# A change to a kernel

A Trainium2 kernel in raw Bass. Each change is traced through the code before it is run; then its result is given, and at the end why.

## The inputs

From the reference program:

~~~python
D_MODEL = 2048
BATCH = 1
SEQ = 256
DEPTH = 2
N_MIXERS = 2
N_ATTN_LAYERS = (DEPTH + 1) // 2
N_REC_LAYERS = DEPTH // 2
N_HEADS = 16
HEAD_DIM = D_MODEL // N_HEADS
MOBA_BLOCK = 256
MOBA_TOPK = 3
Q_CHUNK = 32
NUM_BUCKETS = 32
MAX_DISTANCE = 4096
D_RNN = D_MODEL
N_GATE_BLOCKS = 16
GATE_BLOCK = D_RNN // N_GATE_BLOCKS
CONV_WIDTH = 4
LRU_C = 8.0
D_FF = 4 * D_MODEL
EPS = 1e-6
kernel_name = "moba_rglru_interleaved_trunk"
_drawn_inputs = setup_inputs
def setup_inputs(seed: int = 0) -> dict:
    key = jax.random.key(seed)
    ks = jax.random.split(key, 20)
    f32 = jnp.float32
    nrm = lambda k, shape, s: jax.random.normal(k, shape, f32) * s
    u = jax.random.uniform(ks[13], (N_REC_LAYERS, D_RNN), f32, 0.9, 0.999)
    a0 = u ** (1.0 / LRU_C)
    lam = jnp.log(a0) - jnp.log1p(-a0)
    return {
        "x": nrm(ks[0], (BATCH, SEQ, D_MODEL), 1.0),
        "rel_bias": nrm(ks[1], (NUM_BUCKETS, N_HEADS), 0.5),
        "mix_norm": 1.0 + nrm(ks[2], (DEPTH, D_MODEL), 0.02),
        "mlp_norm": 1.0 + nrm(ks[3], (DEPTH, D_MODEL), 0.02),
        "final_norm": 1.0 + nrm(ks[4], (D_MODEL,), 0.02),
        "attn_w_qkv": nrm(ks[5], (N_ATTN_LAYERS, D_MODEL, 3 * N_HEADS * HEAD_DIM), D_MODEL ** -0.5),
        "attn_w_o": nrm(ks[6], (N_ATTN_LAYERS, N_HEADS * HEAD_DIM, D_MODEL), D_MODEL ** -0.5),
        "rec_w_in": nrm(ks[7], (N_REC_LAYERS, D_MODEL, 2 * D_RNN), D_MODEL ** -0.5),
        "rec_conv_w": nrm(ks[8], (N_REC_LAYERS, CONV_WIDTH, D_RNN), CONV_WIDTH ** -0.5),
        "rec_conv_b": nrm(ks[9], (N_REC_LAYERS, D_RNN), 0.01),
        "rec_w_rg": nrm(ks[10], (N_REC_LAYERS, N_GATE_BLOCKS, GATE_BLOCK, GATE_BLOCK), GATE_BLOCK ** -0.5),
        "rec_b_rg": nrm(ks[11], (N_REC_LAYERS, D_RNN), 0.01),
        "rec_w_ig": nrm(ks[12], (N_REC_LAYERS, N_GATE_BLOCKS, GATE_BLOCK, GATE_BLOCK), GATE_BLOCK ** -0.5),
        "rec_b_ig": nrm(ks[14], (N_REC_LAYERS, D_RNN), 0.01),
        "rec_lambda": lam,
        "rec_w_out": nrm(ks[15], (N_REC_LAYERS, D_RNN, D_MODEL), D_RNN ** -0.5),
        "mlp_w1": nrm(ks[16], (DEPTH, D_MODEL, D_FF), D_MODEL ** -0.5),
        "mlp_w2": nrm(ks[17], (DEPTH, D_FF, D_MODEL), D_FF ** -0.5),
    }
def setup_inputs(seed=0):
    import zlib
    import numpy as np
    out = dict(_drawn_inputs(seed))
    spreads = {}
    factors = {'mix_norm': 3.576,
     'final_norm': 23.732,
     'rec_conv_b': 19.404,
     'rec_b_rg': 169.377,
     'rec_b_ig': 31.142,
     'mlp_norm': 5.136}
    for name, (base, spread) in spreads.items():
        noise = np.random.default_rng([zlib.crc32(name.encode()), seed]).standard_normal(out[name].shape)
        drawn = base * np.exp(spread * noise) if base else spread * noise
        out[name] = __import__('jax').numpy.asarray(drawn.astype(out[name].dtype))
    for name, factor in factors.items():
        out[name] = (out[name] * factor).astype(out[name].dtype)
    return out
~~~

## The kernel

This version passes the check below. Parts that the changes do not touch are left out, as marked.

~~~python
import math
from contextlib import ExitStack
import numpy as np
import concourse.bass as bass
from concourse import mybir
P = 128
SEQ, D, HEADS, HD, DFF = 256, 2048, 16, 128, 8192
TT = SEQ // P
NB = 512
KT = D // P
UNITS = D // NB
PIECE_KT = 2
# ... lines 13 to 17 left out
AHEAD = 3
QUARTERS = DFF // D
# ... lines 20 to 22 left out
SCALE = HD ** -0.5
# ... lines 24 to 27 left out
(V_MIX0, V_MIX1, V_MLP0, V_MLP1, V_CB, V_BR, V_BI, V_LAM, V_W0) = range(9)
# ... lines 29 to 39 left out
def count_uses():
    read, fulls = [0] * 8, [0] * 8
    uses = {}
    def part(keys, iterations=1):
        here, here_full = [0] * 8, [0] * 8
        for key, bank, accumulator in keys:
            uses[key] = [bank, read[bank] + here[bank], 0, fulls[bank] + here_full[bank], 0]
            here[bank] += 1
            here_full[bank] += not accumulator
        for key, bank, _ in keys:
            if iterations > 1:
                uses[key][2], uses[key][4] = here[bank], here_full[bank]
        for b in range(8):
            read[b] += here[b] * iterations
            fulls[b] += here_full[b] * iterations
# ... lines 55 to 58 left out
    def x_blocks(name):
        return [((name, r), 4 + r % 4, False) for r in range(KT // 2)]
# ... lines 61 to 63 left out
    def residual(name, extra):
# ... lines 65 to 67 left out
        return keys + [((name, "xT", r), 6 + r % 2, False) for r in range(KT // 2)]
    def mlp(name):
# ... lines 70 to 72 left out
        for u in range(UNITS):
            keys += acc((name, "w2", u), 2 * (u % 2))
        return keys
    def qkv(name, attn):
        return acc((name, "q"), 0) + acc((name, "k"), 2) + attn + acc((name, "v"), 4) + \
            pair((name, "qT"), 6) + pair((name, "kT"), 6)
    def rec(tail):
        return acc(("gate" + tail,), 2) + pair(("xrT" + tail,), 4) + \
            [(("ri" + tail, c), b, False) for c, b in enumerate((6, 7, 4, 5))] + pair(("gT" + tail,), 6)
    part([(("vecs", 0), 0, False), (("vecs", 1), 1, False)] + x_blocks("x0"))
    part(qkv("qkv0", []))
    part(qkv("qkv", attention("attn")), HEADS // GH - 1)
    part(residual("o", attention("attn3")))
    part(mlp("mlp0"), QUARTERS)
    part(x_blocks("x1") + acc(("xr0",), 0))
    part(rec("") + acc(("xr",), 0), UNITS - 1)
    part(rec("3") + residual("out", []))
    part(mlp("mlp1"), QUARTERS)
    return uses
USES = count_uses()
PARTS = [("qkv0", 3, 1), ("qkv", 3, HEADS // GH - 1), ("o", UNITS, 1), ("mlp0", 2 * UNITS, QUARTERS),
         ("xr0", 1, 1), ("rec", 2, UNITS - 1), ("gate3", 1, 1), ("out", UNITS, 1),
         ("mlp1", 2 * UNITS, QUARTERS)]
# ... lines 96 to 100 left out
SPLIT0 = {"x0": (0, 0), "attn": (8, 2), "attn3": (14, 0), "o": (16, 0), "mlp0": (24, 8), "x1": (56, 0),
          "": (64, 1), "3": (67, 0), "out": (68, 0), "mlp1": (76, 8)}
SQUARED0 = {"mlp0": (0, 4), "mlp1": (16, 4)}
# ... lines 104 to 116 left out
REC_STEPS = {
# ... lines 118 to 127 left out
def trunk(nc, x, rel_bias, mix_norm, mlp_norm, final_norm, attn_w_qkv, attn_w_o, rec_w_in, rec_conv_w,
# ... lines 129 to 135 left out
    def sem(name):
        return ctx.enter_context(nc.semaphore(name))
    xs = sb("xs", [P, TT, D])
    xT_hi, xT_lo = (sb(f"xT_{w}", [P, KT, SEQ], f32r) for w in ("hi", "lo"))
    hT_hi, hT_lo = (sb(f"hT_{w}", [P, KT, SEQ], f32r) for w in ("hi", "lo"))
    raw = sb("raw", [P, RAW_SLOTS, CHUNK_KT, NB])
    w_hi, w_lo = (sb(f"w_{w}", [P, HL_SLOTS, PIECE_KT, NB], f32r) for w in ("hi", "lo"))
    nat = sb("nat", [P, 2, TT, NB])
    junk = sb("junk", [P, NB], bf16)
    ident = sb("ident", [P, P])
    vecs = sb("vecs", [P, NVEC, KT])
    gvec = sb("gvec", [P, NVEC - GV0, GH])
    poly = sb("poly", [P, 5, KT])
# ... lines 149 to 156 left out
    rows96 = sb("rows96", [96, 2, P])
# ... lines 158 to 162 left out
    qT, kT, V = tile_of(0, GH, SEQ), tile_of(1024, GH, SEQ), tile_of(2048, TT, NB)
# ... lines 164 to 169 left out
    gate_w = tile_of(8208, 2 * GH, P)
    gain = tile_of(0, D)
    bank = [ctx.enter_context(nc.psum_tensor(f"bank{b}", [P, NB], f32)) for b in range(8)]
    bank_full = [sem(f"bank_full{b}") for b in range(8)]
    bank_read = [sem(f"bank_read{b}") for b in range(8)]
    dist_dram = nc.dram_tensor("dist_dram", (HEADS, P, 384), f32, kind="Internal").ap()
# ... lines 176 to 182 stand in the diff
    dist_stored = sem("dist_stored")
    bias_loaded = sem("bias_loaded")
    raw_full = [sem(f"raw_full{s}") for s in range(RAW_SLOTS)]
    hi_split = sem("hi_split")
    lo_split = sem("lo_split")
    used = sem("used")
# ... lines 189 to 197 left out
    vecs_ready = sem("vecs_ready")
# ... lines 199 to 218 left out
    def of(key):
        return bank[USES[key][0]]
# ... lines 221 to 223 left out
    def taken(eng, key, i=0):
        b, n, step, _, _ = USES[key]
        eng.wait_ge(bank_read[b], number((n + 1, step), i))
# ... lines 227 to 230 left out
    def piece_no(part, j, i, more=0):
        return number((PIECE0[part] + j + more, PER_LOOP[part]), i)
    def fills(ins, key):
        ins.then_inc(bank_full[USES[key][0]], 1)
    def reads(ins, key):
        ins.then_inc(bank_read[USES[key][0]], 1)
    class Order:
# ... lines 238 to 246 left out
        def link(self, ins):
            self.n += 1
            ins.then_inc(self.done, 1)
            self.eng.wait_ge(self.done, number((self.base + self.n, self.step), self.i))
    block = ctx.enter_context(nc.Block())
    @block.sync
    def _(sp):
        def chunk(part, j, i, src):
            c = PIECE0[part] // 2 + j
            if c >= RAW_SLOTS:
                sp.wait_ge(lo_split, piece_no(part, 2 * j, i, 2 - 2 * RAW_SLOTS))
            sp.dma_start(raw[:, c % RAW_SLOTS, :, :], src).then_inc(raw_full[c % RAW_SLOTS], 16)
        def unit(part, u, i, w, col, q=None, between=None):
            w = w.rearrange("(q c k p) n -> q c p k n", c=CPU_, k=CHUNK_KT, p=P)
            for c in range(CPU_):
                chunk(part, u * CPU_ + c, i, w[0 if q is None else q, c, :, :, bass.ds(col, NB)])
                if between:
                    between(c)
        def load_x(b):
            sp.dma_start(xs[:, :, b * NB:(b + 1) * NB], x_rows[:, :, b * NB:(b + 1) * NB])\
              .then_inc(x_loaded[b], 16)
        def projection_loads(part, w):
            for t in range(0, UNITS * PPU, 2):
# ... lines 270 to 279 stand in the diff
        projection_loads("o", attn_w_o[0])
        def mlp_loads(part, layer):
            with sp.Fori(0, QUARTERS) as i:
                for u in range(UNITS):
                    unit(part, u, i, mlp_w1[layer], i * D + u * NB)
                for u in range(UNITS):
                    unit(part, UNITS + u, i, mlp_w2[layer], u * NB, q=i)
        mlp_loads("mlp0", 0)
        unit("xr0", 0, 0, rec_w_in[0], 0)
        with sp.Fori(0, UNITS - 1) as i:
            unit("rec", 0, i, rec_w_in[0], i * NB + D)
            unit("rec", 1, i, rec_w_in[0], i * NB + NB)
        unit("gate3", 0, 0, rec_w_in[0], D + (UNITS - 1) * NB)
        projection_loads("out", rec_w_out[0])
        mlp_loads("mlp1", 1)
        for b in (3, 0, 2, 1):
            sp.wait_ge(y_out[b], 1)
            sp.dma_start(out_rows[:, :, b * NB:(b + 1) * NB], xs[:, :, b * NB:(b + 1) * NB])\
              .then_inc(stored, 16)
        sp.wait_ge(stored, 16 * UNITS)
    @block.gpsimd
    def _(pool):
        order = Order(pool, pool_order)
        order.link(pool.memset(ident[:, :], 0.0))
        pool.affine_select(out=ident[:, :], in_=ident[:, :], compare_op=ALU.not_equal, fill=1.0, base=0,
                           pattern=[[-1, P]], channel_multiplier=1).then_inc(ident_ready, 1)
        pool.wait_ge(rb_loaded, 16)
        pool.memset(by_dist[:, SEQ:384], MASKED)
        for b, first, end in bucket_runs():
            last = pool.tensor_copy(by_dist[:, SEQ - end:SEQ - first],
                                    rbT[:, b:b + 1].to_broadcast([HEADS, end - first]))
# ... lines 311 to 327 left out
        pool.dma_start(gain, bass.AP(final_norm.tensor, 0, [[0, P], [1, D]])).then_inc(gain_loaded, 16)
    @block.scalar
    def _(act):
        order = Order(act, act_order)
        def split_hi(part, j, i):
            p = PIECE0[part] + j
            if part == "mlp1" and isinstance(i, int) and j >= PER_LOOP[part]:
                return
            c = p // 2
            if p % 2 == 0:
                act.wait_ge(raw_full[c % RAW_SLOTS],
                            number((16 * (c // RAW_SLOTS + 1), 2 * PER_LOOP[part]), i))
            if p >= HL_SLOTS:
                act.wait_ge(used, piece_no(part, j, i, 1 - HL_SLOTS))
            k = p % 2 * PIECE_KT
            act.activation(w_hi[:, p % HL_SLOTS, :, :], raw[:, c % RAW_SLOTS, k:k + PIECE_KT, :], ACT.Copy)\
               .then_inc(hi_split, 1)
        def evacuate(part, u, key, norm, i, to):
            act.wait_ge(used, piece_no(part, (u + 1) * PPU, i))
            act.wait_ge(rstd_ready, norm + 1)
            for t in range(TT):
                reads(act.activation(to[:, t, :], of((*key, t))[:, :], ACT.Copy,
                                     scale=rstd[:, norm, t:t + 1]), (*key, t))
        def hi_gained(key, r, vec, i=0):
            full(act, key, i)
            for kk in range(2):
                k = 2 * r + kk
                last = act.activation(xT_hi[:, k, :], of(key)[:, kk * SEQ:(kk + 1) * SEQ], ACT.Copy,
                                      scale=vecs[:, vec, k:k + 1])
            last.then_inc(hi_taken, 1)
        def sum_squares(norm, b):
            for t in range(TT):
                n = (norm * UNITS + b) * TT + t
                if n:
                    act.wait_ge(sums_ready, n)
                act.activation(junk[:, :], xs[:, t, b * NB:(b + 1) * NB], ACT.Square,
                               accum_out=sums[:, norm, t, b:b + 1]).then_inc(sums_ready, 1)
        def root_mean(norm):
# ... lines 366 to 393 stand in the diff
            for step in steps:
                what, h = step[0], int(step[1])
                if what == "E":
                    act.wait_ge(logits_ready, number((HEAD0[name][0] + h + 1, HEAD0[name][1]), i))
                    for t, (a, b) in enumerate(((0, P), (P, 384))):
# ... lines 399 to 401 left out
                if what == "C":
                    full(act, (name, "PT", h), i)
                    reads(act.activation(probsT[:, h, :], of((name, "PT", h))[:, 0:384], ACT.Copy),
                          (name, "PT", h))
                if what == "A":
# ... lines 407 to 409 left out
                    act.activation(hT_hi[:, bass.ds(g * GH + 2 * h, 2), :],
                                   of(key)[:, :].rearrange("p (a b) -> p a b", a=2), ACT.Copy)\
                       .then_inc(hi_taken, 1)
        def qkv_part(part, i):
            for t in range(3 * PPU):
                split_hi(part, t + AHEAD, i)
                if part == "qkv0":
                    start_steps(t)
                else:
                    attention_steps(LOOP_STEPS["act"].get(t, []), "attn", i)
# ... lines 420 to 425 left out
        qkv_part("qkv0", 0)
        with act.Fori(0, HEADS // GH - 1) as i:
            qkv_part("qkv", i)
        def after_block(name, u, norm, vec):
            for r in (2 * u, 2 * u + 1):
                hi_gained((name, "xT", r), r, vec)
            sum_squares(norm, u)
        def projection(name, norm, vec, steps):
            for t in range(UNITS * PPU):
                split_hi(name, t + AHEAD, 0)
                steps(t)
                if t - 3 in DONE:
                    after_block(name, DONE.index(t - 3), norm, vec)
            after_block(name, UNITS - 1, norm, vec)
            root_mean(norm)
        projection("o", 1, V_MLP0, lambda t: attention_steps(TAIL_STEPS["act"].get(t, []), "attn3", 0))
        def mlp_quarter(part, i, norm_after, final):
            for t in range(2 * UNITS * PPU):
                split_hi(part, t + AHEAD, i)
                u, k = divmod(t, PPU)
                if k == PPU - 1 and u < UNITS:
                    taken(act, (part, "w1", u, 1), i)
                    act.activation(nat[:, u % 2, :, :], nat[:, u % 2, :, :], ACT.Square).then_inc(squared, 1)
                if k == 2 and 1 <= u <= UNITS:
                    for r in range(2):
                        key = (part, "hT", u - 1, r)
                        full(act, key, i)
                        act.activation(hT_hi[:, 4 * (u - 1) + 2 * r:4 * (u - 1) + 2 * r + 2, :],
                                       of(key)[:, :].rearrange("p (a b) -> p a b", a=2), ACT.Copy)\
                           .then_inc(hi_taken, 1)
                if final and k == 1 and u > UNITS:
                    taken(act, (part, "w2", u - 1 - UNITS, 1), i)
                    sum_squares(norm_after, u - 1 - UNITS)
        def mlp(part, norm_after):
            with act.Fori(0, QUARTERS - 1) as i:
# ... lines 461 to 474 stand in the diff
                evacuate("xr0", 0, ("xr0",), 2, 0, nat[:, 0, :, :])
        def gv(vec, c):
            return gvec[:, vec - GV0, c:c + 1]
        def rec_steps(steps, tail, i):
            for step in steps:
                if step == "pad":
                    for r in range(2):
                        full(act, ("xrT" + tail, r), i)
                        reads(act.activation(xpad[:, 2 * r:2 * r + 2, PAD:],
                                             of(("xrT" + tail, r))[:, :].rearrange("p (a b) -> p a b", a=2),
                                             ACT.Copy), ("xrT" + tail, r))
                if step == "tanh_r":
                    for c in range(GH):
                        full(act, ("ri" + tail, c), i)
                        last = act.activation(t_r[:, c, :], of(("ri" + tail, c))[:, 0:SEQ], ACT.Tanh,
                                              scale=0.5, bias=gv(V_BR, c))
                    order.link(last)
                if step == "tanh_i":
                    for c in range(GH):
                        reads(act.activation(t_i[:, c, :], of(("ri" + tail, c))[:, SEQ:2 * SEQ], ACT.Tanh,
                                             scale=0.5, bias=gv(V_BI, c)), ("ri" + tail, c))
# ... lines 496 to 511 left out
                if step == "g_copy":
                    for r in range(2):
                        full(act, ("gT" + tail, r), i)
                        act.activation(g_t[:, 2 * r:2 * r + 2, :],
                                       of(("gT" + tail, r))[:, :].rearrange("p (a b) -> p a b", a=2), ACT.Copy)
                if step == "g_square":
                    for r in range(2):
                        reads(act.activation(g_2[:, 2 * r:2 * r + 2, :],
                                             of(("gT" + tail, r))[:, :].rearrange("p (a b) -> p a b", a=2),
# ... lines 521 to 524 left out
                if step == "y_hi":
                    act.wait_ge(y_ready, number((GROUP0[tail][0] + 1, GROUP0[tail][1]), i))
                    g = UNITS - 1 if tail else i
                    act.activation(hT_hi[:, bass.ds(g * GH, GH), :], g_t[:, :, :], ACT.Copy)\
                       .then_inc(hi_taken, 1)
        with act.Fori(0, UNITS - 1) as i:
# ... lines 531 to 539 stand in the diff
            rec_steps(REC_STEPS["act"].get(t, []), "3", 0)
        projection("out", 3, V_MLP1, lambda t: rec_steps(REC_STEPS["act"].get(t + PPU, []), "3", 0))
        mlp("mlp1", 4)
        act.activation(poly[:, 0, 0:1], eps[:, :], ACT.Sqrt)
        taken(act, ("mlp1", "w2", UNITS - 1, 1), QUARTERS - 1)
        sum_squares(4, UNITS - 1)
        root_mean(4)
        act.wait_ge(rstd_ready, 5)
        act.wait_ge(gained, UNITS - 1)
        for b in (0, 1):
            for t in range(TT):
                last = act.activation(xs[:, t, b * NB:(b + 1) * NB], xs[:, t, b * NB:(b + 1) * NB], ACT.Copy,
# ... lines 552 to 554 left out
    def _(dve):
        order = Order(dve, dve_order)
        def split_lo(part, j, i):
            p = PIECE0[part] + j
            if part == "mlp1" and isinstance(i, int) and j >= PER_LOOP[part]:
                return
            k = p % 2 * PIECE_KT
            dve.wait_ge(hi_split, piece_no(part, j, i, 1))
            dve.tensor_tensor(w_lo[:, p % HL_SLOTS, :, :], raw[:, p // 2 % RAW_SLOTS, k:k + PIECE_KT, :],
                              w_hi[:, p % HL_SLOTS, :, :].bitcast(f32), ALU.subtract).then_inc(lo_split, 1)
        def lo_gained(key, r, vec, split, i=0):
            dve.wait_ge(hi_taken, split + 1)
            for kk in range(2):
                k = 2 * r + kk
                last = dve.scalar_tensor_tensor(xT_lo[:, k, :], of(key)[:, kk * SEQ:(kk + 1) * SEQ],
                                                vecs[:, vec, k:k + 1], xT_hi[:, k, :].bitcast(f32),
                                                ALU.mult, ALU.subtract)
            reads(last, key)
        def lo_plain(key, k, split, i):
            dve.wait_ge(hi_taken, split)
            reads(dve.tensor_tensor(hT_lo[:, k, :], of(key)[:, :].rearrange("p (a b) -> p a b", a=2),
# ... lines 576 to 578 left out
            dve.reduce_sum(ssum[:, norm, :], sums[:, norm, :, :], AX.X).then_inc(ssum_ready, 1)
            dve.wait_ge(rms_ready, norm + 1)
            dve.reciprocal(rstd[:, norm, :], rms[:, norm, :]).then_inc(rstd_ready, 1)
        def add_to_x(part, pieces, key, b, i):
            dve.wait_ge(used, piece_no(part, pieces, i))
            for t in range(TT):
# ... lines 585 to 614 stand in the diff
                order.link(dve.tensor_scalar(z, e, 2.0, None, ALU.add))
                order.link(dve.reciprocal(p, z))
                order.link(dve.tensor_tensor(z, e, p, ALU.mult))
                order.link(dve.tensor_tensor(z2, z, z, ALU.mult))
                order.link(dve.tensor_scalar(p, z2, 1.0 / 17, None, ALU.mult))
                for n in range(7, 0, -1):
                    order.link(dve.scalar_tensor_tensor(p, p, 1.0 / (2 * n + 1), z2, ALU.add, ALU.mult))
                order.link(dve.scalar_tensor_tensor(p, p, 1.0, z, ALU.add, ALU.mult))
                order.link(dve.tensor_scalar(low, lam, 0.0, 2.0, ALU.min, ALU.mult))
                order.link(dve.scalar_tensor_tensor(vecs[:, V_L2, :], p, -4.0, low, ALU.mult, ALU.add))
                order.link(dve.tensor_scalar(vecs[:, V_L4, :], vecs[:, V_L2, :], 2.0, None, ALU.mult))
        def attention_steps(steps, name, i):
            split = SPLIT0[name]
            g = i if name == "attn" else HEADS // GH - 1
            for step in steps:
                what, h = step[0], int(step[1])
                parts = ((0, P), (P, 384))
                if what == "L":
                    key = (name, "S", h)
                    full(dve, key, i)
                    dve.scalar_tensor_tensor(probs[:, h, 0:P], of(key)[:, 0:P], SCALE,
                                             bias[:, g * GH + h, P:SEQ], ALU.mult, ALU.add)
                    ins = dve.scalar_tensor_tensor(probs[:, h, P:384], of(key)[:, P:384], SCALE,
                                                   bias[:, g * GH + h, :], ALU.mult, ALU.add)
                    reads(ins, key)
                    taken(dve, key, i)
# ... lines 641 to 644 left out
                if what == "N":
                    dve.wait_ge(exp_done, number((HEAD0[name][0] + h + 1, HEAD0[name][1]), i))
                    order.link(dve.reciprocal(stat[:, 2, h, :], stat[:, 1, h, :]))
                    for t, (a, b) in enumerate(parts):
                        last = dve.tensor_scalar(probs[:, h, a:b], probs[:, h, a:b], stat[:, 2, h, t:t + 1],
                                                 None, ALU.mult)
# ... lines 651 to 654 left out
        def copy_heads(key, to, i):
            for r in range(2):
                full(dve, (*key, r), i)
                reads(dve.tensor_copy(to[:, 2 * r:2 * r + 2, :],
                                      of((*key, r))[:, :].rearrange("p (a b) -> p a b", a=2)), (*key, r))
        def qkv_part(part, i):
            for t in range(3 * PPU):
                split_lo(part, t + AHEAD, i)
                if part == "qkv0":
                    start_steps(t)
                else:
                    attention_steps(LOOP_STEPS["dve"].get(t, []), "attn", i)
# ... lines 667 to 670 left out
        qkv_part("qkv0", 0)
        dve.wait_ge(bias_loaded, 16)
        with dve.Fori(0, HEADS // GH - 1) as i:
            order.enter(GH, i)
            qkv_part("qkv", i)
            order.leave(HEADS // GH - 1)
        def projection(name, norm, vec, steps):
            for t in range(UNITS * PPU):
                split_lo(name, t + AHEAD, 0)
                steps(t)
                if t - 3 in DONE:
                    u = DONE.index(t - 3)
                    for r in (2 * u, 2 * u + 1):
                        lo_gained((name, "xT", r), r, vec, SPLIT0[name][0] + r)
# ... lines 685 to 687 left out
            for r in (KT // 2 - 2, KT // 2 - 1):
                lo_gained((name, "xT", r), r, vec, SPLIT0[name][0] + r)
            inverse_rms(norm)
        projection("o", 1, V_MLP0, lambda t: attention_steps(TAIL_STEPS["dve"].get(t, []), "attn3", 0))
        def mlp_quarter(part, norm, i, final=False):
            for t in range(2 * UNITS * PPU):
                split_lo(part, t + AHEAD, i)
                u, k = divmod(t, PPU)
                if k == 2 and 1 <= u <= UNITS:
                    for r in range(2):
                        n = 2 * (u - 1) + r
                        lo_plain((part, "hT", u - 1, r), slice(2 * n, 2 * n + 2),
                                 number((SPLIT0[part][0] + n + 1, SPLIT0[part][1]), i), i)
                if k == PPU - 1 and u < UNITS:
                    dve.wait_ge(used, piece_no(part, (u + 1) * PPU, i))
                    dve.wait_ge(rstd_ready, norm + 1)
                    for b in range(TT):
                        key = (part, "w1", u, b)
                        reads(dve.tensor_scalar(nat[:, u % 2, b, :], of(key)[:, :], rstd[:, norm, b:b + 1],
                                                0.0, ALU.mult, ALU.max), key)
                if k == PPU - 1 and u >= UNITS:
                    add_to_x(part, t + 1, (part, "w2", u - UNITS), u - UNITS, i)
                if final and k == 3 and u > UNITS:
# ... lines 711 to 713 left out
                    for n in range(TT):
                        last = dve.tensor_tensor(xs[:, n, b * NB:(b + 1) * NB], xs[:, n, b * NB:(b + 1) * NB],
                                                 gain[:, b * NB:(b + 1) * NB], ALU.mult)
                    last.then_inc(gained, 1)
        def mlp(part, norm):
            with dve.Fori(0, QUARTERS - 1) as i:
# ... lines 720 to 735 stand in the diff
            return gvec[:, vec - GV0, c:c + 1]
        def rec_steps(steps, tail, i):
            g = UNITS - 1 if tail else i
            n = GROUP0[tail]
            for step in steps:
                if step == "conv0":
                    order.link(dve.tensor_copy(gvec[:, :, :], vecs[:, GV0:NVEC, bass.ds(g * GH, GH)]))
                    taken(dve, ("xrT" + tail, 1), i)
                    for c in range(GH):
                        last = dve.tensor_scalar(xc[:, c, :], xpad[:, c, PAD:], gv(V_W0 + PAD, c), gv(V_CB, c),
                                                 ALU.mult, ALU.add)
                    order.link(last)
                if step in ("conv1", "conv2", "conv3"):
                    j = PAD - int(step[4])
                    for c in range(GH):
                        last = dve.scalar_tensor_tensor(xc[:, c, :], xpad[:, c, j:j + SEQ], gv(V_W0 + j, c),
                                                        xc[:, c, :], ALU.mult, ALU.add)
                    if j:
                        order.link(last)
                    else:
                        last.then_inc(conv_done, 1)
                if step == "u":
                    taken(dve, ("ri" + tail, GH - 1), i)
                    order.link(dve.scalar_tensor_tensor(t_i[:, :, :], t_i[:, :, :], 1.0, xc[:, :, :],
                                                        ALU.add, ALU.mult))
                if step == "a":
                    dve.wait_ge(root_done, number((n[0] + 1, n[1]), i))
                    order.link(dve.scalar_tensor_tensor(t_r[:, :, :], e_a[:, :, :], 1.0, t_r[:, :, :],
                                                        ALU.add, ALU.mult))
                    order.link(dve.tensor_scalar(t_r[:, :, :], t_r[:, :, :], 1.0, None, ALU.add))
                if step == "b":
                    order.link(dve.scalar_tensor_tensor(e_a[:, :, :], e_a[:, :, :], 1.0, root[:, :, :],
                                                        ALU.add, ALU.mult))
                    order.link(dve.tensor_tensor(e_a[:, :, :], e_a[:, :, :], t_i[:, :, :], ALU.mult))
                if step == "scan":
                    for c in range(GH):
                        last = dve.tensor_tensor_scan(root[:, c, :], t_r[:, c, :], e_a[:, c, :], 0.0,
                                                      ALU.mult, ALU.add)
                    order.link(last)
                if step == "g_poly":
                    taken(dve, ("gT" + tail, 1), i)
                    dve.scalar_tensor_tensor(g_2[:, :, :], g_2[:, :, :], 1.0, g_t[:, :, :], ALU.add, ALU.mult)\
                       .then_inc(g_poly_done, 1)
                if step == "gelu":
                    dve.wait_ge(g_tanh_done, number((n[0] + 1, n[1]), i))
                    order.link(dve.scalar_tensor_tensor(g_t[:, :, :], g_2[:, :, :], 1.0, g_t[:, :, :],
                                                        ALU.add, ALU.mult))
                if step == "y":
                    dve.scalar_tensor_tensor(g_t[:, :, :], root[:, :, :], 0.25, g_t[:, :, :],
                                             ALU.mult, ALU.mult).then_inc(y_ready, 1)
                if step == "y_lo":
                    dve.wait_ge(hi_taken, number((SPLIT0[tail][0] + 1, SPLIT0[tail][1]), i))
# ... lines 788 to 790 left out
        with dve.Fori(0, UNITS - 1) as i:
# ... lines 792 to 795 left out
            order.leave(UNITS - 1)
        for t in range(PPU):
            split_lo("gate3", t + AHEAD, 0)
            rec_steps(REC_STEPS["dve"].get(t, []), "3", 0)
        projection("out", 3, V_MLP1, lambda t: rec_steps(REC_STEPS["dve"].get(t + PPU, []), "3", 0))
# ... lines 801 to 804 left out
        for t in range(TT):
            last = dve.scalar_tensor_tensor(xs[:, t, b * NB:], xs[:, t, b * NB:], rstd[:, 4, t:t + 1],
                                            gain[:, b * NB:], ALU.mult, ALU.mult)
        last.then_inc(y_out[b], 1)
        dve.wait_ge(gained, UNITS - 1)
        for t in range(TT):
            last = dve.tensor_scalar(xs[:, t, 2 * NB:3 * NB], xs[:, t, 2 * NB:3 * NB], rstd[:, 4, t:t + 1],
                                     None, ALU.mult)
        last.then_inc(y_out[2], 1)
    @block.tensor
    def _(pe):
        def piece(part, j, i, key, lhs, before=None, k0=None):
# ... lines 817 to 824 left out
            for kk in range(PIECE_KT):
                k = k0 * PIECE_KT + kk
                wh, wl = w_hi[:, p % HL_SLOTS, kk, :], w_lo[:, p % HL_SLOTS, kk, :]
                for t in range(TT):
                    o, rows = of((*key, t))[:, :], slice(t * P, (t + 1) * P)
                    pe.matmul(o, hi[:, k, rows], wh, start=k == 0, stop=False)
                    pe.matmul(o, hi[:, k, rows], wl, start=False, stop=False)
                    last = pe.matmul(o, lo[:, k, rows], wh, start=False, stop=k == KT - 1)
            last.then_inc(used, 1)
        def x_block(key, r):
            free(pe, key)
            for kk in range(2):
                for t in range(TT):
                    k = 2 * r + kk
                    last = pe.transpose(of(key)[:, kk * SEQ + t * P:kk * SEQ + (t + 1) * P],
                                        xs[:, t, k * P:(k + 1) * P], ident[:, :])
            fills(last, key)
        def nat_block(key, slot, i):
            for r in range(2):
                free(pe, (*key, r), i)
                for kk in range(2):
                    for t in range(TT):
                        k = 2 * r + kk
                        last = pe.transpose(of((*key, r))[:, kk * SEQ + t * P:kk * SEQ + (t + 1) * P],
                                            nat[:, slot, t, k * P:(k + 1) * P], ident[:, :])
# ... lines 850 to 863 stand in the diff
                key = (name, {"S": "S", "T": "PT", "V": "PV"}[what], h)
                o = of(key)
                free(pe, key, i)
                if what == "S":
                    pe.matmul(o[:, 0:P], qT[:, h, 0:P], kT[:, h, 0:P], start=True, stop=True)
                    fills(pe.matmul(o[:, P:384], qT[:, h, P:SEQ], kT[:, h, :], start=True, stop=True), key)
                if what == "T":
                    pe.wait_ge(probs_ready, number((HEAD0[name][0] + h + 1, HEAD0[name][1]), i))
                    for n in range(3):
                        last = pe.transpose(o[:, n * P:(n + 1) * P], probs[:, h, n * P:(n + 1) * P], ident[:, :])
                    fills(last, key)
                if what == "V":
                    for n in range(2):
                        head = 2 * h + n
                        taken(pe, (name, "PT", head), i)
# ... lines 879 to 881 left out
                        last = pe.matmul(o[:, n * SEQ + P:(n + 1) * SEQ], V[:, 1, cols],
                                         probsT[:, head, SEQ:384], start=False, stop=True)
                    fills(last, key)
        def qkv_part(part, i, before=None):
            for t in range(3 * PPU):
                u = t // PPU
# ... lines 888 to 895 stand in the diff
                if t == 2 * PPU + 2:
                    taken(pe, (part, "k", 1), i)
                    nat_block((part, "kT"), 1, i)
        qkv_part("qkv0", 0, lambda k: taken(pe, ("x0", k)))
        with pe.Fori(0, HEADS // GH - 1) as i:
            qkv_part("qkv", i)
        def projection(name, steps, before):
            for t in range(UNITS * PPU):
# ... lines 904 to 906 left out
                if t - 2 in DONE:
                    u = DONE.index(t - 2)
                    taken(pe, (name, "acc", u, 1))
                    for r in (2 * u, 2 * u + 1):
                        x_block((name, "xT", r), r)
            taken(pe, (name, "acc", UNITS - 1, 1))
            for r in (KT // 2 - 2, KT // 2 - 1):
                x_block((name, "xT", r), r)
        def o_left(k):
            if k >= PPU - 2:
                taken(pe, ("attn3", "PV", k - (PPU - 2)))
            elif k == 0:
                taken(pe, ("attn", "PV", 1), HEADS // GH - 2)
                taken(pe, ("attn", "PV", 0), HEADS // GH - 2)
        attention_steps(TAIL_STEPS["pe"][-1], "attn3", 0)
        projection("o", lambda t: attention_steps(TAIL_STEPS["pe"].get(t, []), "attn3", 0), o_left)
        def mlp(part, source):
            with pe.Fori(0, QUARTERS) as i:
                for t in range(2 * UNITS * PPU):
                    u, k = divmod(t, PPU)
                    if u < UNITS:
                        piece(part, t, i, (part, "w1", u), xT,
                              (lambda k: taken(pe, (source, "xT", k))) if u == 0 else None)
                    else:
                        piece(part, t, i, (part, "w2", u - UNITS), hT,
                              (lambda k: taken(pe, (part, "hT", k // 2, k % 2), i)) if u == UNITS else None)
                    if k == 1 and 1 <= u <= UNITS:
# ... lines 934 to 949 stand in the diff
                if step == "xrT":
                    staged()
                    nat_block(("xrT" + tail,), 0, i)
                if step == "ri":
                    pe.wait_ge(gate_w_loaded, number((32 * (n[0] + 1), 32 * n[1]), i))
                    pe.wait_ge(conv_done, number((n[0] + 1, n[1]), i))
                    for c in range(GH):
                        key = ("ri" + tail, c)
                        free(pe, key, i)
                        for m in range(2):
                            last = pe.matmul(of(key)[:, m * SEQ:(m + 1) * SEQ], gate_w[:, m * GH + c, :],
                                             xc[:, c, :], start=True, stop=True)
                        fills(last, key)
                if step == "gT":
                    taken(pe, ("gate" + tail, 1), i)
                    nat_block(("gT" + tail,), 1, i)
        with pe.Fori(0, UNITS - 1) as i:
            for t in range(2 * PPU):
                piece("rec", t, i, ("gate",) if t < PPU else ("xr",), xT)
                rec_steps(REC_STEPS["pe"].get(t, []), "", i,
                          lambda: pe.wait_ge(bank_read[1], number((USES[("xr0", 1)][1] + 1, 1), i)))
        for t in range(PPU):
            piece("gate3", t, 0, ("gate3",), xT)
            rec_steps(REC_STEPS["pe"].get(t, []), "3", 0, lambda: taken(pe, ("xr", 1), UNITS - 2))
# ... lines 974 to 976 left out
        projection("out", lambda t: rec_steps(REC_STEPS["pe"].get(t + PPU, []), "3", 0, None), y_left)
        mlp("mlp1", "out")
    ctx.close()
_OUT = ((1, SEQ, D), "float32")
def kernel(**inputs):
    import concourse.bacc as _bacc
    from concourse.bass_utils import run_bass_kernel_spmd as _run
    names = ["x", "rel_bias", "mix_norm", "mlp_norm", "final_norm", "attn_w_qkv", "attn_w_o", "rec_w_in",
# ... lines 985 to 996 left out
~~~

## The check

Each version is built for the chip and then run in the instruction-level simulator with its race detector on. The run must end, and the outputs must be finite and agree with the reference within bounds. A version can fail by a data race, a semaphore race, a deadlock, NaN or inf, wrong values, a read of memory that it has not written, or a refusal by the build. The simulator fills memory that was never written with NaN and refuses most reads of bytes that still belong to an earlier tile.

## Change 1, to the kernel above

~~~diff
--- before.py
+++ after.py
@@ -176,7 +176,7 @@
     x_rows = x[0].rearrange("(t p) d -> p t d", p=P)
     out_rows = out[0].rearrange("(t p) d -> p t d", p=P)
     x_loaded = [sem(f"x_loaded{b}") for b in range(UNITS)]
-    vecs_loaded = sem("vecs_loaded")
+    vecs_loaded = [sem("vecs_loaded0"), sem("vecs_loaded1")]
     ident_ready = sem("ident_ready")
     rb_loaded = sem("rb_loaded")
     dist_ready = sem("dist_ready")
@@ -270,10 +270,10 @@
                 u, k = PROJECTION[t]
                 chunk(part, t // 2, 0, w.rearrange("(c k p) n -> c p k n", k=CHUNK_KT, p=P)
                       [k // 2, :, :, u * NB:(u + 1) * NB])
+        sp.dma_start(rows96[0:32, 0, :], mix_norm.rearrange("l (c p) -> (l c) p", p=P)).then_inc(vecs_loaded[0], 16)
         load_x(0)
-        load_x(1)
         for n in range(3):
-            unit("qkv0", n, 0, attn_w_qkv[0], n * D, between=(lambda c: c < 2 and load_x(2 + c)) if n == 0 else None)
+            unit("qkv0", n, 0, attn_w_qkv[0], n * D, between=(lambda c: c < 3 and load_x(1 + c)) if n == 0 else None)
         with sp.Fori(0, HEADS // GH - 1) as i:
             for n in range(3):
                 unit("qkv", n, i, attn_w_qkv[0], i * NB + (n * D + NB))
@@ -366,28 +366,33 @@
             act.wait_ge(ssum_ready, norm + 1)
             act.activation(rms[:, norm, :], ssum[:, norm, :], ACT.Sqrt, scale=1.0 / D, bias=eps[:, :])\
                .then_inc(rms_ready, 1)
-        act.dma_start(rows96[0:32, 0, :], mix_norm.rearrange("l (c p) -> (l c) p", p=P)).then_inc(vecs_loaded, 16)
-        act.dma_start(rows96[32:64, 0, :], mlp_norm.rearrange("l (c p) -> (l c) p", p=P)).then_inc(vecs_loaded, 16)
+        act.dma_start(rows96[32:64, 0, :], mlp_norm.rearrange("l (c p) -> (l c) p", p=P))\
+           .then_inc(vecs_loaded[0], 16)
         for n, v in ((4, rec_conv_b), (5, rec_b_rg), (6, rec_b_ig), (7, rec_lambda)):
             act.dma_start(rows96[n % 6 * KT:(n % 6 + 1) * KT, n // 6, :], v[0].rearrange("(c p) -> c p", p=P))\
-               .then_inc(vecs_loaded, 16)
+               .then_inc(vecs_loaded[n // 6], 16)
         act.dma_start(rows96[32:96, 1, :], rec_conv_w[0].rearrange("j (c p) -> (j c) p", p=P))\
-           .then_inc(vecs_loaded, 16)
+           .then_inc(vecs_loaded[1], 16)
         act.dma_start(rbT[:, :], rel_bias.rearrange("b h -> h b")).then_inc(rb_loaded, 16)
+        act.wait_ge(ident_ready, 1)
+        act.activation(junk[:, 0:1], ident[:, 0:1], ACT.Copy)
         act.wait_ge(vecs_ready, 1)
-        for r in range(4):
-            hi_gained(("x0", r), r, V_MIX0)
-            if r < AHEAD:
-                split_hi("qkv0", r, 0)
+        def left_hi(name, vec, t):
+            for r in (2 * t + 2, 2 * t + 3):
+                if r < KT // 2:
+                    hi_gained((name, r), r, vec)
+        left_hi("x0", V_MIX0, -1)
+        for j in range(AHEAD):
+            split_hi("qkv0", j, 0)
         def start_steps(t):
-            if t < 2:
-                for r in (4 + 2 * t, 5 + 2 * t):
-                    hi_gained(("x0", r), r, V_MIX0)
-            if 2 <= t < 2 + UNITS:
-                act.wait_ge(x_loaded[t - 2], 16)
-                sum_squares(0, t - 2)
+            left_hi("x0", V_MIX0, t)
+            if t in (3, 4):
+                for b in (2 * t - 6, 2 * t - 5):
+                    act.wait_ge(x_loaded[b], 16)
+                    sum_squares(0, b)
+            if t == 5:
+                root_mean(0)
             if t == 6:
-                root_mean(0)
                 act.wait_ge(min_ready, 1)
                 act.activation(poly[:, 1, :], poly[:, 0, :], ACT.Exp).then_inc(expl_ready, 1)
         def attention_steps(steps, name, i):
@@ -461,14 +466,11 @@
                 mlp_quarter(part, i, norm_after, False)
             mlp_quarter(part, QUARTERS - 1, norm_after, True)
         mlp("mlp0", 2)
-        for r in range(4):
-            hi_gained(("x1", r), r, V_MIX1)
+        left_hi("x1", V_MIX1, -1)
         for t in range(PPU):
             split_hi("xr0", t + AHEAD, 0)
-            if t < 2:
-                for r in (4 + 2 * t, 5 + 2 * t):
-                    hi_gained(("x1", r), r, V_MIX1)
-            if t == 2:
+            left_hi("x1", V_MIX1, t)
+            if t == 3:
                 sum_squares(2, UNITS - 1)
                 root_mean(2)
             if t == PPU - 1:
@@ -531,9 +533,9 @@
             order.enter(REC_LINKS_ACT, i)
             for t in range(2 * PPU):
                 split_hi("rec", t + AHEAD, i)
-                rec_steps(REC_STEPS["act"].get(t, []), "", i)
                 if t == 2 * PPU - 1:
                     evacuate("rec", 1, ("xr",), 2, i, nat[:, 0, :, :])
+                rec_steps(REC_STEPS["act"].get(t, []), "", i)
             order.leave(UNITS - 1)
         for t in range(PPU):
             split_hi("gate3", t + AHEAD, 0)
@@ -585,30 +587,31 @@
                 reads(dve.tensor_tensor(xs[:, t, b * NB:(b + 1) * NB], of((*key, t))[:, :],
                                         xs[:, t, b * NB:(b + 1) * NB], ALU.add), (*key, t))
         dve.memset(eps[:, :], EPS)
-        for n in range(2):
+        def take_vecs(n):
             full(dve, ("vecs", n))
-            ins = dve.tensor_copy(vecs[:, 6 * n:6 * n + 6, :],
-                                  of(("vecs", n))[:, 0:96].rearrange("p (a b) -> p a b", a=6))
-            reads(ins, ("vecs", n))
-        taken(dve, ("vecs", 1))
-        dve.tensor_scalar(vecs[:, V_BR:V_BI + 1, :], vecs[:, V_BR:V_BI + 1, :], 0.5, None, ALU.mult)\
-           .then_inc(vecs_ready, 1)
-        def lo_x0(r):
-            lo_gained(("x0", r), r, V_MIX0, SPLIT0["x0"][0] + r)
-        for r in range(4):
-            lo_x0(r)
-            if r < AHEAD:
-                split_lo("qkv0", r, 0)
+            reads(dve.tensor_copy(vecs[:, 6 * n:6 * n + 6, :],
+                                  of(("vecs", n))[:, 0:96].rearrange("p (a b) -> p a b", a=6)), ("vecs", n))
+        def left_lo(name, vec, t):
+            for r in (2 * t + 2, 2 * t + 3):
+                if r < KT // 2:
+                    lo_gained((name, r), r, vec, SPLIT0[name][0] + r)
+        take_vecs(0)
+        taken(dve, ("vecs", 0))
+        dve.tensor_scalar(vecs[:, V_BR, :], vecs[:, V_BR, :], 0.5, None, ALU.mult).then_inc(vecs_ready, 1)
+        left_lo("x0", V_MIX0, -1)
+        for j in range(AHEAD):
+            split_lo("qkv0", j, 0)
         lam, low, e, z, z2, p = vecs[:, V_LAM, :], poly[:, 0, :], poly[:, 1, :], poly[:, 2, :], \
             poly[:, 3, :], poly[:, 4, :]
         def start_steps(t):
-            if t < 2:
-                lo_x0(4 + 2 * t)
-                lo_x0(5 + 2 * t)
-            if t == 4:
+            left_lo("x0", V_MIX0, t)
+            if t == 3:
+                take_vecs(1)
+                taken(dve, ("vecs", 1))
+                order.link(dve.tensor_scalar(vecs[:, V_BI, :], vecs[:, V_BI, :], 0.5, None, ALU.mult))
                 order.link(dve.tensor_scalar(z, lam, -1.0, None, ALU.mult))
                 dve.tensor_tensor(low, lam, z, ALU.min).then_inc(min_ready, 1)
-            if t == 6:
+            if t == 5:
                 inverse_rms(0)
             if t == PPU:
                 dve.wait_ge(expl_ready, 1)
@@ -720,16 +723,11 @@
                 mlp_quarter(part, norm, i)
             mlp_quarter(part, norm, QUARTERS - 1, part == "mlp1")
         mlp("mlp0", 1)
-        def lo_x1(r):
-            lo_gained(("x1", r), r, V_MIX1, SPLIT0["x1"][0] + r)
-        for r in range(4):
-            lo_x1(r)
+        left_lo("x1", V_MIX1, -1)
         for t in range(PPU):
             split_lo("xr0", t + AHEAD, 0)
-            if t < 2:
-                lo_x1(4 + 2 * t)
-                lo_x1(5 + 2 * t)
-            if t == 2:
+            left_lo("x1", V_MIX1, t)
+            if t == 3:
                 dve.memset(xpad[:, :, 0:PAD], 0.0)
                 inverse_rms(2)
         def gv(vec, c):
@@ -850,14 +848,19 @@
                 fills(last, (*key, r))
         xT, hT = (xT_hi, xT_lo), (hT_hi, hT_lo)
         pe.wait_ge(ident_ready, 1)
-        pe.wait_ge(vecs_loaded, 16 * 7)
-        for n in range(2):
+        def turn_vecs(n, loads):
+            pe.wait_ge(vecs_loaded[n], 16 * loads)
             fills(pe.transpose(of(("vecs", n))[:, 0:96], rows96[:, n, :], ident[0:96, 0:96]), ("vecs", n))
-        def x0_blocks(first, end):
-            for r in range(first, end):
-                pe.wait_ge(x_loaded[r * 2 * P // NB], 16)
-                x_block(("x0", r), r)
-        x0_blocks(0, 4)
+        def left_blocks(name, t):
+            for r in (2 * t + 2, 2 * t + 3):
+                if r < KT // 2:
+                    if name == "x0":
+                        pe.wait_ge(x_loaded[r // 2], 16)
+                    else:
+                        taken(pe, ("mlp0", "w2", r // 2, 1), QUARTERS - 1)
+                    x_block((name, r), r)
+        turn_vecs(0, 4)
+        left_blocks("x0", -1)
         def attention_steps(steps, name, i):
             for step in steps:
                 what, h = step[0], int(step[1])
@@ -888,8 +891,10 @@
                 piece(part, t, i, (part, "qkv"[u]), xT, before if u == 0 else None)
                 if part == "qkv":
                     attention_steps(LOOP_STEPS["pe"].get(t, []), "attn", i)
-                elif t < 2:
-                    x0_blocks(4 + 2 * t, 6 + 2 * t)
+                else:
+                    left_blocks("x0", t)
+                    if t == 2:
+                        turn_vecs(1, 3)
                 if t == 2 * PPU - 3:
                     taken(pe, (part, "q", 1), i)
                     nat_block((part, "qT"), 0, i)
@@ -934,16 +939,10 @@
                         pe.wait_ge(squared, number((SQUARED0[part][0] + u, SQUARED0[part][1]), i))
                         nat_block((part, "hT", u - 1), (u - 1) % 2, i)
         mlp("mlp0", "o")
-        def x1_block(r):
-            taken(pe, ("mlp0", "w2", r // 2, 1), QUARTERS - 1)
-            x_block(("x1", r), r)
-        for r in range(4):
-            x1_block(r)
+        left_blocks("x1", -1)
         for t in range(PPU):
             piece("xr0", t, 0, ("xr0",), xT, lambda k: taken(pe, ("x1", k)))
-            if t < 2:
-                x1_block(4 + 2 * t)
-                x1_block(5 + 2 * t)
+            left_blocks("x1", t)
         def rec_steps(steps, tail, i, staged):
             n = GROUP0[tail]
             for step in steps:
~~~

### Trace

1. The diff, in order.
- `vecs_loaded` becomes two semaphores.
- SP: the `mix_norm` load into `rows96[0:32, 0, :]` moves to SP. `load_x(1..3)` now follow the first three chunks of unit 0.
- ACT: other vector loads count on `vecs_loaded[n // 6]`. A warm-up Copy writes `junk[:, 0:1]`. `left_hi` takes two x0 blocks per step. `sum_squares` moves to t = 3, 4 and `root_mean(0)` to t = 5. The x1 blocks follow the same pattern, with its sums at t = 3. In `rec`, `evacuate` at t = 15 precedes `rec_steps`.
- DVE: `take_vecs(0)` at the start; `take_vecs(1)` at t = 3 with one more link; `inverse_rms(0)` at t = 5; `left_lo` for x0 and x1, `inverse_rms(2)` at t = 3.
- PE: `turn_vecs(0, 4)` early, `turn_vecs(1, 3)` after piece t = 2 of `qkv0`; `left_blocks` for x0 and x1.

2. Are the load counts right? Semaphore 0 gets `mix_norm`, `mlp_norm`, n = 4 and n = 5: 4 x 16 = 64, and `turn_vecs(0, 4)` waits for 64. Semaphore 1 gets n = 6, n = 7 and `rec_conv_w`: 48, and the wait is 48. Rows of slot 0: 0:32, 32:64, 64:80, 80:96. Rows of slot 1: 0:16, 16:32, 32:96. All 96 rows of each slot are written before its transpose. Two queues add to semaphore 0, but the wait is for the full total, which the Trainium skill (DMA: Bandwidth & Descriptors) names as the value that means all data landed. This closes.

3. Are the halves of `vecs` ready for their readers? `V_BR` is row 5, in half 0, and is halved after `taken(dve, ("vecs", 0))`. `V_MIX0` is row 0, also half 0. `V_BI` and `V_LAM` are rows 6 and 7, copied at DVE t = 3 before their readers: `taken(dve, ("vecs", 1))` stands in front of both. ACT's `poly` Exp waits on `min_ready`. This closes as far as printed.

4. Do the x0 blocks keep order? PE makes r = 0, 1 first, then r = 2, 3 after piece 0, r = 4, 5 after piece 1, r = 6, 7 after piece 2. Piece t needs block t through `taken(pe, ("x0", k))`: piece 1 needs r = 1, piece 2 needs r = 2, piece 7 needs r = 7. All are issued earlier. Banks are 4 + r % 4; block 4 reuses bank 4 and `free` in `x_block` guards it. `hi_taken` rises by one per block, and DVE waits for r + 1. SP delivers `x_loaded[b]`, b = r // 2, without depending on PE at that point, for the three chunks of unit 0. This closes.

5. Where does the late `("vecs", 1)` transpose land? `count_uses` is unchanged: `part([(("vecs", 0), 0, False), (("vecs", 1), 1, False)] + x_blocks("x0"))`. So `("vecs", 1)` is bank 1, use number 0. The next part starts with `acc((name, "q"), 0)`. The body of `acc` is left out, but `bank_read[1]` paired with `USES[("xr0", 1)]`, from `acc(("xr0",), 0)`, shows that half t of an accumulator at bank 0 sits in bank t. So `("qkv0", "q", 1)` is bank 1, with its recorded predecessor count `read[1]` = 1.

6. Which reads can satisfy that count? The q accumulation opens at `qkv0` t = 0, with `start=k == 0`. The guard for a key of this table is `bank_read[1] >= 1`. The first increment of `bank_read[1]` comes from `take_vecs(1)`, now in DVE `start_steps(3)`. It first waits `full(dve, ("vecs", 1))`, which is PE's fill in `turn_vecs(1, 3)`. That is issued after piece t = 2. In program order on PE: piece 0 (needs the read of vecs 1), piece 1, piece 2, then the transpose that enables the read. Nothing else reads bank 1 earlier: `evacuate` of q needs `used` to reach 8.

7. Does `piece` really wait for its bank at the start? Its head (lines 817 to 824) and the body of `free` are left out. The table records a predecessor read count for accumulator keys too, and the reuse of banks 0 and 1 between `w1`, `w2` and later accumulations, with no other printed PE wait on the preceding `bank_read`, needs such a guard. In the old order vecs 1 was transposed before any piece, so a wait for 1 was met by DVE's copy. With the guard present, PE stops in piece 0.

8. What do the others do then? DVE finishes `take_vecs(0)`, x0 blocks 0 and 1 and `split_lo` 0 to 2, then `split_lo` 3, then waits in `left_lo` t = 0 for `hi_taken` 3. ACT waits `full` of `("x0", 2)`, which PE issues only after piece 0. DVE never gets to t = 3. The cycle is PE piece 0 -> read of vecs 1 -> DVE t = 3 -> PE after piece 2. It is independent of timing.

9. What if the hidden head had no such wait? Then the transpose at t = 2 would write columns 0:96 of bank 1 in the middle of the q group for tokens 128:256, and later pieces with `start=False` would add onto, or overwrite, damaged sums. The PSUM page of the Trainium skill says a transpose with the first flag clears the bits of the whole bank on its quadrants. On a chip that would be wrong q values rather than a hang. Either way bank 1 is not free at t = 2.

10. Remaining places. The warm-up write of `junk[:, 0:1]` has no increment before the first `sum_squares`; that Square comes at t = 3, beyond the stall. `root_mean(0)` on ACT and `inverse_rms(0)` on DVE both stand at t = 5, before the q evacuation at t = 7 or later. The x1 blocks use `taken` of `w2` r // 2 exactly as before, with banks 4 to 7 guarded. `evacuate` for `rec` before `rec_steps` at t = 15 depends on left-out step tables; the printed waits in `evacuate` are on `used` 16 pieces on and `rstd_ready`, neither fed by ACT's own step at t = 15.

11. Weighing: the bank 1 ordering is certain on every schedule and is met in the first piece of the first projection, before the `junk` write pair or anything later. The forecast is a hang with PE waiting on `bank_read[1]`; the residual doubt is the hidden head of `piece`.

Verdict before the run: it deadlocks (chance of passing: 3 in 100).

### Result

The version deadlocked.

~~~text
DeadlockException: Deadlock detected!
simulate(): machine quiescent with 21 timeline(s) still parked — deadlock:
  core 0 I-2959: parked on SemWait { wait: SyncWait { sync_type: semaphore, id: 134, ant_name: Some("hi_taken"), wait_mode: sem_ge_imm, wait_value: Some(3), wait_reg: None }, receive_overhead_ns: 7 }
  core 0 I-4907: parked on SemWait { wait: SyncWait { sync_type: semaphore, id: 109, ant_name: Some("bank_read1"), wait_mode: sem_ge_imm, wait_value: Some(1), wait_reg: None }, receive_overhead_ns: 12 }
  core 0 I-66: parked on SemWait { wait: SyncWait { sync_type: semaphore, id: 132, ant_name: Some("lo_split"), wait_mode: sem_ge_imm, wait_value: Some(6), wait_reg: None }, receive_overhead_ns: 0 }
[cut]
~~~

## Trying a fix

Steps 5 to 8 found it: I-4907 on `bank_read1` 1 is PE's guard for q, I-2959 on `hi_taken` 3 is DVE in `left_lo`, and I-66 on `lo_split` 6 is SP behind them. The message is cut. `("vecs", 1)` needs a bank idle until DVE t = 3; bank 3 is.

~~~diff
--- before.py
+++ after.py
@@ -80,5 +80,5 @@
         return acc(("gate" + tail,), 2) + pair(("xrT" + tail,), 4) + \
             [(("ri" + tail, c), b, False) for c, b in enumerate((6, 7, 4, 5))] + pair(("gT" + tail,), 6)
-    part([(("vecs", 0), 0, False), (("vecs", 1), 1, False)] + x_blocks("x0"))
+    part([(("vecs", 0), 0, False), (("vecs", 1), 3, False)] + x_blocks("x0"))
     part(qkv("qkv0", []))
     part(qkv("qkv", attention("attn")), HEADS // GH - 1)
~~~

With `("vecs", 1)` in bank 3, q in bank 1 has no predecessor. The late transpose precedes k, which opens at piece 8 and waits for DVE's read at t = 3. `USES` recounts both banks, and the printed waits take their numbers from it. The remaining risks are a left-out line tied to the old bank, the left-out link bookkeeping, and the warm-up `junk` write, which a wait on `used` likely orders before the first Square. Chance of passing: 84 in 100.

The patched version passed the check.

The run confirms that moving `("vecs", 1)` to bank 3 ends the deadlock; the patched version was not run on a chip. The patch cures the fault and keeps change 1 whole. What it adds is that k's use of bank 3, from piece 8, comes after DVE's copy at t = 3. That bank 3 is idle until then, and that `used` orders the `junk` writes, rested on left-out lines; the pass fits both.

## Why change 1 failed

The deciding rule is in the code: `USES` counts assume that the uses of a bank are issued in table order. Before the change, PE issued both vector transposes before any piece, and DVE copied both before its first `lo_x0`, so table order and issue order agreed.

The wait inside `piece` is not printed, but the message shows it. The cycle is made of semaphore waits, so a chip would hang as well (not run).

The trace in hindsight. The forecast was right. Steps 6 and 8 decided it. Steps 5 and 7 inferred the bank of `acc` and the wait in `piece` from left-out lines; the parked wait confirms both and makes step 9's branch moot.

Step 7 is partly false: "no other printed PE wait on the preceding `bank_read`". Printed ones exist for later accumulations, such as `taken(pe, ("xr", 1), UNITS - 2)` and the wait on `USES[("xr0", 1)][1] + 1`; the conclusion stands.

The `junk` write and the `rec` order of step 10 are also in the patched version, which passed the check.

To carry over. When a fill of a PSUM bank is moved later in an engine's program, check that the bank's use table still lists its uses in issue order, and that no earlier use waits for the moved one's reader.
